# A change to a kernel

A Trainium2 kernel in Tile. Each change is traced through the code before it is run; then its result is given, and at the end why.

## The inputs

From the reference program:

~~~python
D_MODEL = 1024
BATCH = 1
SEQ = 512
DEPTH = 2
N_A_LAYERS = DEPTH // 2
N_B_LAYERS = DEPTH - N_A_LAYERS
D_SSM = D_MODEL
SSM_GROUP = 16
N_GROUPS = D_SSM // SSM_GROUP
STATE = 64
N_HEADS = 16
HEAD_DIM = 64
D_ATT = N_HEADS * HEAD_DIM
D_FF = 2816
CONV_W = 3
Q_BLOCK = 128
EPS = 1e-6
DT_MIN = 1e-3
DT_MAX = 1e-1
kernel_name = "yoco_s5_stickbreaking_convffn"
_drawn_inputs = setup_inputs
def setup_inputs(seed: int = 0) -> dict:
    key = jax.random.key(seed)
    ks = jax.random.split(key, 24)
    f32 = jnp.float32
    nrm = lambda k, shape, s: jax.random.normal(k, shape, f32) * s
    n_idx = jnp.arange(STATE, dtype=f32)
    return {
        "x": jax.random.normal(ks[0], (BATCH, SEQ, D_MODEL), f32),
        "norm_mix": 1.0 + nrm(ks[1], (DEPTH, D_MODEL), 0.02),
        "norm_ffn": 1.0 + nrm(ks[2], (DEPTH, D_MODEL), 0.02),
        "norm_kv": 1.0 + nrm(ks[3], (D_MODEL,), 0.02),
        "norm_final": 1.0 + nrm(ks[4], (D_MODEL,), 0.02),
        "ssm_w_in": nrm(ks[5], (N_A_LAYERS, D_MODEL, D_SSM), D_MODEL ** -0.5),
        "ssm_a_re": -0.5 * jnp.exp(nrm(ks[6], (N_A_LAYERS, N_GROUPS, STATE), 0.05)),
        "ssm_a_im": math.pi * n_idx + nrm(ks[7], (N_A_LAYERS, N_GROUPS, STATE), 0.01),
        "ssm_log_dt": jax.random.uniform(ks[8], (N_A_LAYERS, N_GROUPS), f32,
                                         minval=math.log(DT_MIN), maxval=math.log(DT_MAX)),
        "ssm_b_re": nrm(ks[9], (N_A_LAYERS, N_GROUPS, STATE, SSM_GROUP), (2 * SSM_GROUP) ** -0.5),
        "ssm_b_im": nrm(ks[10], (N_A_LAYERS, N_GROUPS, STATE, SSM_GROUP), (2 * SSM_GROUP) ** -0.5),
        "ssm_c_re": nrm(ks[11], (N_A_LAYERS, N_GROUPS, SSM_GROUP, STATE), (2 * STATE) ** -0.5),
        "ssm_c_im": nrm(ks[12], (N_A_LAYERS, N_GROUPS, SSM_GROUP, STATE), (2 * STATE) ** -0.5),
        "ssm_d": nrm(ks[13], (N_A_LAYERS, N_GROUPS, SSM_GROUP), 1.0),
        "ssm_w_glu": nrm(ks[14], (N_A_LAYERS, D_SSM, 2 * D_MODEL), D_SSM ** -0.5),
        "kv_w": nrm(ks[15], (D_MODEL, 2 * D_ATT), D_MODEL ** -0.5),
        "attn_w_q": nrm(ks[16], (N_B_LAYERS, D_MODEL, D_ATT), D_MODEL ** -0.5),
        "attn_w_o": nrm(ks[17], (N_B_LAYERS, D_ATT, D_MODEL), D_ATT ** -0.5),
        "ffn_w_up": nrm(ks[18], (DEPTH, D_MODEL, 2 * D_FF), D_MODEL ** -0.5),
        "ffn_conv_w": nrm(ks[19], (DEPTH, CONV_W, 1, D_FF), CONV_W ** -0.5),
        "ffn_conv_b": nrm(ks[20], (DEPTH, D_FF), 0.01),
        "ffn_w_down": nrm(ks[21], (DEPTH, D_FF, D_MODEL), D_FF ** -0.5),
    }
def setup_inputs(seed=0):
    import zlib
    import numpy as np
    out = dict(_drawn_inputs(seed))
    spreads = {}
    factors = {'norm_mix': 5.397,
     'norm_ffn': 2.792,
     'norm_kv': 5.365,
     'norm_final': 2.871,
     'ssm_a_re': 8.0,
     'ssm_b_re': 3.203,
     'ssm_b_im': 3.168,
     'ssm_c_re': 3.215,
     'ssm_c_im': 3.161,
     'ffn_conv_b': 8.0}
    for name, (base, spread) in spreads.items():
        noise = np.random.default_rng([zlib.crc32(name.encode()), seed]).standard_normal(out[name].shape)
        drawn = base * np.exp(spread * noise) if base else spread * noise
        out[name] = __import__('jax').numpy.asarray(drawn.astype(out[name].dtype))
    for name, factor in factors.items():
        out[name] = (out[name] * factor).astype(out[name].dtype)
    return out
~~~

## The kernel

This version passes the check below. Parts that the changes do not touch are left out, as marked.

~~~python
from contextlib import ExitStack
import concourse.bass as bass
import concourse.tile as tile
from concourse import mybir
from concourse._compat import with_exitstack
F32 = mybir.dt.float32
F32R = mybir.dt.float32r
I32 = mybir.dt.int32
AF = mybir.ActivationFunctionType
ALU = mybir.AluOpType
MUL, ADD, SUB, MAX, MIN = ALU.mult, ALU.add, ALU.subtract, ALU.max, ALU.min
PSUM = bass.MemoryType.PSUM
DRAM = bass.MemoryType.DRAM
P = 128
S = 512
KT = 8
NH = 16
FT = 22
FF_CHUNKS = ((0, 8), (8, 15), (15, 22))
EPS = 1e-6
AW = 22
TP = {"ta": 10, "tb": 6}
EARLY = 5
MAGIC = 12582912.0
NMIX0, NFFN0, NKV, NMIX1, NFFN1, NFIN = range(6)
def bc(ap, axis, shape):
    return ap.unsqueeze(axis).to_broadcast(shape)
@with_exitstack
def trunk(ctx: ExitStack, tc: tile.TileContext, A, out):
    nc = tc.nc
    V, SC, PE, GP = nc.vector, nc.scalar, nc.tensor, nc.gpsimd
    const = ctx.enter_context(tc.tile_pool(name="const", bufs=1))
    wp = ctx.enter_context(tc.tile_pool(name="wp", bufs=3))
    tp = ctx.enter_context(tc.tile_pool(name="tp", bufs=1))
    sm = ctx.enter_context(tc.tile_pool(name="sm", bufs=2))
    dr = ctx.enter_context(tc.tile_pool(name="dr", bufs=3, space=DRAM))
    cur = {}
    class Work:
        def __init__(self, name, space=None, **bufs):
            self.name, self.space, self.bufs = name, space, bufs
        def __enter__(self):
            kw = {"space": self.space} if self.space else {}
            self.pool = tc.tile_pool(name=self.name, bufs=1, **kw)
            cur["p" if self.space else "w"] = (self.pool.__enter__(), self.bufs)
        def __exit__(self, *a):
            self.pool.__exit__(*a)
    def Banks(name, **bufs):
        return Work(name, PSUM, **bufs)
    def T(name, dt=F32, tag=None):
        if tag in TP:
            return tp.tile([P, S], dt, tag=tag, name=name, bufs=TP[tag])
        pool, bufs = cur["w"]
        return pool.tile([P, S], dt, tag=tag, name=name, bufs=bufs[tag])
    def N(name, tag, bufs):
        return sm.tile([P, S], F32, tag=tag, name=name, bufs=bufs)
    def B(name, tag="b"):
        pool, bufs = cur["p"]
        return pool.tile([P, S], F32, tag=tag, name=name, bufs=bufs[tag])
    def mm(o, lhsT, rhs, start, stop):
        PE.matmul(o, lhsT=lhsT, rhs=rhs, start=start, stop=stop, skip_group_check=True)
    def stt(o, a, s, b, op0, op1, eng=None):
        (eng or V).scalar_tensor_tensor(out=o, in0=a, scalar=s, in1=b, op0=op0, op1=op1)
    def tt(o, a, b, op, eng=None):
        (eng or V).tensor_tensor(out=o, in0=a, in1=b, op=op)
    def ts(o, a, s1, s2=None, op0=MUL, op1=None):
        if s2 is None:
            V.tensor_scalar(out=o, in0=a, scalar1=s1, scalar2=None, op0=op0)
        else:
            V.tensor_scalar(out=o, in0=a, scalar1=s1, scalar2=s2, op0=op0, op1=op1)
    par = const.tile([P, 168], F32, name="par")
    nc.sync.dma_start(out=par, in_=A["par"])
    cst = par[:, 0:48].rearrange("p (i k) -> p i k", i=6)
    x = const.tile([P, KT, S], F32, name="x")
    for k in range(0, KT, 2):
        nc.sync.dma_start(out=x[:, k:k + 2], in_=A["xT"][:, k:k + 2])
    ident = const.tile([P, P], F32, name="ident")
    nc.scalar.dma_start(out=ident, in_=A["ident"])
    ones = const.tile([P, P], F32, name="ones")
    GP.memset(ones, 1.0)
    def gcol(i, k):
        return cst[:, i, k:k + 1]
    def load_split(src, cols, gain=None, name="w", dma=None):
        raw = wp.tile([P, 8 * P], F32, tag="raw", name=name + "r", bufs=3)[:, :cols * P]
        (dma or nc.sync).dma_start(out=raw, in_=src)
        if gain is not None:
            i, ks = gain if isinstance(gain, tuple) else (gain, slice(0, KT))
            g = cst[:, i, ks]
            n = ks.stop - ks.start
            r3 = raw.rearrange("p (k n) -> p k n", k=n)
            tt(r3, r3, bc(g, 2, [P, n, 8 * P // n]), MUL)
        hi = wp.tile([P, 8 * P], F32R, tag="hi", name=name + "h")[:, :cols * P]
        lo = wp.tile([P, 8 * P], F32R, tag="lo", name=name + "l")[:, :cols * P]
        SC.copy(out=hi, in_=raw)
        tt(lo, raw, hi, SUB)
        return hi, lo
    def gemm(bank, w, xs, k0=0, k1=KT):
        hi, lo = w
        for k in range(k0, min(k1, len(xs))):
            xh, xl = xs[k]
            c = slice(k * P, (k + 1) * P)
            mm(bank, hi[:, c], xh, k == 0, False)
            mm(bank, hi[:, c], xl, False, False)
            mm(bank, lo[:, c], xh, False, k == k1 - 1)
    def split_x(k, gain, perm=False):
        xk = x[:, k]
        tag = "ta" if k < 5 else "tb"
        h, l = T("xh", F32R, tag), T("xl", F32R, tag)
        ho, lo_ = h, l
# ... lines 109 to 112 left out
        if gain is None:
            SC.copy(out=ho, in_=xk)
            tt(lo_, xk, ho, SUB)
        else:
            SC.activation(out=ho, in_=xk, func=AF.Copy, scale=gcol(gain, k))
            stt(lo_, xk, gcol(gain, k), ho, MUL, SUB)
        return h, l
    def rstd(b, stag="st"):
        v = sm.tile([P, 4], F32, name="sv")
        ts(v, b[:, 0:4], 1.0 / 1024.0, EPS, MUL, ADD)
        it = sm.tile([P, 4], I32, name="si")
        ts(it, v.bitcast(I32), 1, op0=ALU.logical_shift_right)
        f = sm.tile([P, 4], F32, name="sf")
        V.tensor_copy(out=f, in_=it)
        yi = sm.tile([P, 4], I32, name="sy")
        ts(yi, f, -1.0, 1597463007.0, MUL, ADD)
        r = sm.tile([P, 4], F32, name="sr0")
        V.tensor_copy(out=r, in_=yi.bitcast(F32))
        for n in range(3):
            q = sm.tile([P, 4], F32, name="sq2")
            tt(q, r, r, MUL)
            stt(q, q, -0.5, v, MUL, MUL)
            r2 = sm.tile([P, 4], F32, name=f"sr{n + 1}")
            stt(r2, q, 1.5, r, ADD, MUL)
            r = r2
        dg = N("dg", "sq", 1)
        dg3 = dg.rearrange("p (a c) -> p a c", c=P)
        tt(dg3, bc(ident, 1, [P, 4, P]), bc(r, 2, [P, 4, P]), MUL)
        b2 = B("rbp", stag)
        mm(b2, ones, dg, True, True)
        rb = N("rb", "rb", 1)
        SC.copy(out=rb, in_=b2)
        return rb, r
    class Stat:
        def __init__(self):
            self.acc = None
        def add(self, k):
            sq = N("sq", "sq", 1) if self.acc is not None else N("acc", "acc", 1)
            SC.activation(out=sq, in_=x[:, k], func=AF.Square)
            if self.acc is None:
                self.acc = sq
            else:
                tt(self.acc, self.acc, sq, ADD)
        def finish(self, stag="st"):
            b = B("stat", stag)
            for i in range(4):
                mm(b[:, i:i + 1], self.acc[:, i * P:(i + 1) * P], ones[:, 0:1], True, True)
            return rstd(b, stag)
    def s5(st_next):
        with Banks("s5p", st=1, u=2, kk=1, bt=1, v=1, y=1, yt=1), \
                tc.tile_pool(name="s5", bufs=1) as sp, ExitStack() as wctx:
            def L(name, shape, bufs=None, dt=F32):
                return sp.tile([P] + shape, dt, name=name, **({"bufs": bufs} if bufs else {}))
            ldt, are, aim = par[:, 48:80], par[:, 80:112], par[:, 112:144]
            sd, eye16 = par[:, 144:152], par[:, 152:168]
            nid = L("nid", [P], dt=F32R)
            SC.activation(out=nid, in_=ident, func=AF.Copy, scale=-1.0)
            def T16(name, tag):
                return T(name, tag=tag).rearrange("p (a h) -> p a h", h=16)
            br, bi, ci = T16("br", "p"), T16("bi", "p"), T16("ci", "wv")
            cr = L("cr", [32, 16])
            def v4(t, a=4):
                return t.rearrange("p (a b) -> p a b", a=a)
            u8s, ys = [], []
            xs, sq, bus = [], [], []
            for k in range(KT):
                xg = T("xg", tag="ys")
                SC.activation(out=xg.rearrange("p (j c) -> p j c", j=8),
                              in_=x[:, k].rearrange("p (c j) -> p j c", j=8)[:, ::-1], func=AF.Copy,
                              scale=gcol(NMIX0, k))
                xs.append(xg)
            for k in range(KT):
                t = T("sq", tag="ys")
                SC.activation(out=t, in_=x[:, k], func=AF.Square)
                sq.append(t)
            wis = []
            def w_load(n, q):
                raw = wp.tile([P, 8 * P], F32, tag="raw", name="wi", bufs=3)
                q.dma_start(out=raw, in_=A["w_in"][n])
                wis.append(raw)
            w_load(0, GP)
            w_load(1, nc.sync)
            for t, n in ((br, "b_re"), (bi, "b_im"), (cr, "c_re"), (ci, "c_im")):
                nc.sync.dma_start(out=t, in_=A[n])
            w_load(2, nc.sync)
            def w_in(n):
                if n > 2:
                    w_load(n, GP)
                raw = wis[n]
                bu = B("u", "u")
                for k in range(KT):
                    mm(bu, raw[:, k * P:k * P + P], xs[k], k == 0, k == KT - 1)
                bus.append(bu)
            def u_out(n):
                u = T("u", tag="ta")
                tt(u.rearrange("p (j c) -> p j c", j=8), bus[n].rearrange("p (j c) -> p j c", j=8),
                   rb.rearrange("p (c j) -> p j c", j=8)[:, ::-1], MUL)
                us = dr.tile([8, 16, 8, 64], F32, tag="us", name="us")
                nc.sync.dma_start(out=us.rearrange("j h g c -> (h g) j c"), in_=u.rearrange("p (j c) -> p j c", j=8))
                u8 = T("u8", tag="ta")
                nc.sync.dma_start(out=u8, in_=us.rearrange("j h g c -> (j h) (g c)"))
                u8s.append(u8)
            w_in(0)
            bst = B("stat", "st")
            for k in range(KT):
                for i in range(4):
                    mm(bst[:, i:i + 1], sq[k][:, i * P:(i + 1) * P], ones[:, 0:1], k == 0 and i == 0, k == KT - 1)
            w_in(1)
            rb, _ = rstd(bst)
            u_out(0)
            u_out(1)
            small, blocks = [], []
            def s32(dt=F32):
                i = len(small)
                if i % 16 == 0:
                    blocks.append(T("small", tag=("rv", "xv", "y8")[i // 16]))
                small.append(blocks[-1][:, 32 * (i % 16):32 * (i % 16) + 32])
                return small[i] if dt == F32 else small[i].bitcast(dt)
            def op2(a, b, op):
                o = s32()
                tt(o, a, b, op)
                return o
            zc, k, r, p = s32(), s32(), s32(), s32()
            def exp_acc(z):
# ... lines 237 to 248 left out
                stt(o, p, 1.0, e.bitcast(F32), ADD, MUL)
                return o
            dt = exp_acc(ldt)
            mag = exp_acc(op2(are, dt, MUL))
# ... lines 253 to 278 left out
            ts(sg, sg, -1.0, 1.0, MUL, ADD)
            sq = op2(b0, sg, MUL)
            cq = op2(sg, sq, SUB)
            cosp = op2(op2(cs_, cq, MUL), op2(sn, sq, MUL), SUB)
            sinp = op2(op2(sn, cq, MUL), op2(cs_, sq, MUL), ADD)
            abr, abi = op2(mag, cosp, MUL), op2(mag, sinp, MUL)
            den = op2(op2(are, are, MUL), op2(aim, aim, MUL), ADD)
# ... lines 286 to 294 left out
            def cmul(xr, xi, yr, yi, o_r, o_i, tmp):
                ta, tb = tmp
                tt(ta, xr, yr, MUL)
                tt(tb, xi, yi, MUL)
                tt(o_r, ta, tb, SUB)
                tt(ta, xr, yi, MUL)
                tt(tb, xi, yr, MUL)
                tt(o_i, ta, tb, ADD)
            pwr, pwi, pws = L("pwr", [32, 9]), L("pwi", [32, 9]), L("pws", [32, 9])
            V.memset(pwr[:, :, 0], 1.0)
# ... lines 305 to 308 left out
            for lo, n in ((2, 1), (3, 2), (5, 4)):
                b_ = lo - 1
                sh = [P, 32, n]
                cmul(pwr[:, :, 1:1 + n], pwi[:, :, 1:1 + n],
                     pwr[:, :, b_:b_ + 1].to_broadcast(sh), pwi[:, :, b_:b_ + 1].to_broadcast(sh),
                     pwr[:, :, lo:lo + n], pwi[:, :, lo:lo + n], (pt1[:, :, :n], pt2[:, :, :n]))
            tt(pws, pwr, pwi, ADD)
            sh16 = [P, 32, 16]
            tmpa, tmpb, bbr, bbi = T16("tmpa", "bn"), T16("tmpb", "bn"), T16("bbr", "bt"), T16("bbi", "bt")
            cmul(br, bi, bc(fr, 2, sh16), bc(fi, 2, sh16), bbr, bbi, (tmpa, tmpb))
            bar, bad, bas = L("bar", [32, 16]), L("bad", [32, 16]), L("bas", [32, 16])
            cmul(bbr, bbi, bc(abr, 2, sh16), bc(abi, 2, sh16), bar, tmpb, (tmpa, bas))
            tt(bad, tmpb, bar, SUB)
            tt(bas, tmpb, bar, ADD)
            bdr, bdi = L("bdr", [32, 32]), L("bdi", [32, 32])
            GP.memset(bdr, 0.0)
            GP.memset(bdi, 0.0)
            for g2 in range(2):
                rows, cols = slice(64 * g2, 64 * g2 + 64), slice(g2, 32, 2)
                SC.copy(out=bdr[rows, :, cols], in_=bbr[rows])
                SC.copy(out=bdi[rows, :, cols], in_=bbi[rows])
            cdn, cs2 = L("cdn", [32, 16]), L("cs2", [32, 16])
            tt(cdn, cr, ci, SUB)
            tt(cs2, ci, cr, ADD)
            mg2 = op2(mag, mag, MUL)
            mg4 = op2(mg2, mg2, MUL)
            mg8 = L("mg8", [32])
            tt(mg8, mg4, mg4, MUL)
            rot = L("rot", [9, 2, 32])
            V.tensor_copy(out=rot[:, 0, 0], in_=cosp)
            V.tensor_copy(out=rot[:, 0, 1], in_=sinp)
            ra, rb_ = s32(), s32()
            for i in range(8):
# ... lines 342 to 345 left out
                stt(rot[:, i + 1, 1], er, 2.0, ei, MUL, MUL)
            tb = L("tb", [2, 32, 64])
            V.memset(tb[:, 0, :, 0:1], 1.0)
            V.memset(tb[:, 1, :, 0:1], 0.0)
            sp2 = wctx.enter_context(tc.tile_pool(name="s5w", bufs=2))
            sh8 = [P, 4, 8, 16]
            def v5(t):
                return t.rearrange("p (a e h) -> p a e h", a=4, e=8)
            def rotations(half):
                hp = slice(16 * half, 16 * half + 16)
                tbh = tb[:, :, hp]
                for lv in range(6):
                    n = 1 << lv
                    sh = [P, 2, 16, n]
                    q1, q2 = (wp.tile([P, 8 * P], F32, tag=t, name="tq")
                              .rearrange("p (r q c) -> p r q c", r=2, q=16)[:, :, :, :n] for t in ("hi", "lo"))
                    er, ei = rot[:, 3 + lv, 0], rot[:, 3 + lv, 1]
                    for q_, e_ in ((q1, er), (q2, ei)):
                        if lv < 5:
                            tt(q_, tbh[:, :, :, :n], e_[:, hp].unsqueeze(1).unsqueeze(3).to_broadcast(sh), MUL)
                        else:
                            for i in range(16):
                                SC.activation(out=q_[:, :, i], in_=tbh[:, :, i, :n], func=AF.Copy,
                                              scale=e_[:, 16 * half + i:16 * half + i + 1])
                    tt(tbh[:, 0, :, n:2 * n], q1[:, 0], q2[:, 1], SUB)
                    tt(tbh[:, 1, :, n:2 * n], q1[:, 1], q2[:, 0], ADD)
            unit = {}
            def operators(n):
                pr = slice(4 * n, 4 * n + 4)
                cmr, cmn = T("cmr", tag="tb"), T("cmn", tag="tb")
                k1, k2 = T("k1", tag="k"), T("k2", tag="k")
                tt(v5(k1), bc(cr[:, pr], 2, sh8), bc(pws[:, pr, 0:8], 3, sh8), MUL)
                tt(v5(k2), bc(cs2[:, pr], 2, sh8), bc(pwi[:, pr, 0:8], 3, sh8), MUL)
                tt(cmr, k1, k2, SUB)
                k3 = T("k3", tag="k")
                tt(v5(k3), bc(cdn[:, pr], 2, sh8), bc(pwr[:, pr, 0:8], 3, sh8), MUL)
                tt(cmn, k3, k1, SUB)
                bk = B("kk", "kk")
                for q in range(4):
                    o = bk[32 * q:32 * q + 32, 0:128]
                    mm(o, bdr[:, 4 * n + q], v4(cmr)[:, q], True, False)
                    mm(o, bdi[:, 4 * n + q], v4(cmn)[:, q], False, True)
                kx = sp2.tile([P, 240], F32, name="kx", bufs=1)
                GP.memset(kx[:, 0:112], 0.0)
                SC.copy(out=kx[:, 112:240], in_=bk[:, 0:128])
                stt(kx[:, 112:128], eye16, sd[:, n:n + 1], kx[:, 112:128], MUL, ADD)
                ksc = dr.tile([4, 8, 16, 2, 128], F32, tag="ks", name="ks")
                for q in range(4):
                    k0 = kx[32 * q:32 * q + 32, 0:128]
                    win = bass.AP(k0.tensor, k0.offset, [list(k0.ap[0]), [16, 8], [1, 128]])
                    nc.sync.dma_start(out=ksc[q].rearrange("i h g c -> (h g) i c"), in_=win)
                mt8 = sp2.tile([P, 8, 128], F32, name="m8")
                nc.sync.dma_start(out=mt8.rearrange("p (q g) c -> p q (g c)", q=4),
                                  in_=ksc.rearrange("q i h g c -> (i h) q (g c)"))
                bnr, bni = T("bnr", tag="bn"), T("bni", tag="bn")
                k1, k2, k3 = (T("k", tag="k") for _ in range(3))
                tt(v5(k1), bc(bar[:, pr], 2, sh8), bc(pws[:, pr, 0:8], 3, sh8), MUL)
                tt(v5(k2), bc(bas[:, pr], 2, sh8), bc(pwi[:, pr, 0:8], 3, sh8), MUL)
                tt(bnr, k1, k2, SUB)
                tt(v5(k3), bc(bad[:, pr], 2, sh8), bc(pwr[:, pr, 0:8], 3, sh8), MUL)
                tt(bni, k3, k1, ADD)
                bts = []
                for b_ in (bnr, bni):
                    pb = B("bt", "bt")
                    for q in range(4):
                        PE.transpose(v4(pb)[:, q], v4(b_)[:, q], ident)
                    bt = T("bts", tag="bt")
                    SC.copy(out=bt, in_=pb)
                    bts.append(bt)
                unit[n] = cmr, cmn, mt8, bts
            def states(n):
                pr = slice(4 * n, 4 * n + 4)
                u83 = v4(u8s[n], 8)
                bts = unit[n][3]
                vb = B("v", "v")
                vb4 = vb.rearrange("p (r q c) -> p r q c", r=2, q=4)
                for ri in range(2):
                    for q in range(4):
                        for g2 in range(2):
                            mm(vb4[64 * g2:64 * g2 + 64, ri, q],
                               v4(bts[ri])[:, q, 64 * g2:64 * g2 + 64], u83[:, 2 * q + g2], True, True)
                tc_, ts_ = tb[:, 0, pr].rearrange("p q c -> p (q c)"), tb[:, 1, pr].rearrange("p q c -> p (q c)")
                sh2 = [P, 2, 256]
                p1, p2 = T("p1", tag="p"), T("p2", tag="p")
                a1, a2 = v4(p1, 2), v4(p2, 2)
                tt(a1, v4(vb, 2), bc(tc_, 1, sh2), MUL)
                tt(a2, v4(vb, 2), bc(ts_, 1, sh2), MUL)
                wv = T("wv", tag="wv")
                tt(wv[:, 0:256], a1[:, 0], a2[:, 1], ADD)
                tt(wv[:, 256:512], a1[:, 1], a2[:, 0], SUB)
                rv = T("rv", tag="rv")
                m_ = sp2.tile([P, 256], F32, name="mt", bufs=1)
                m4 = v4(m_)
                GP.tensor_copy(out=m4, in_=bc(mg8[:, pr], 2, [P, 4, 64]))
                GP.memset(m4[:, :, 0:1].rearrange("p q o -> p (q o)"), 0.0)
                for ri in range(2):
                    c = slice(256 * ri, 256 * ri + 256)
                    V.tensor_tensor_scan(out=rv[:, c], data0=m_, data1=wv[:, c], initial=0.0, op0=MUL, op1=ADD)
                p1, p2 = T("p1", tag="p"), T("p2", tag="p")
                a1, a2 = v4(p1, 2), v4(p2, 2)
                tt(a1, v4(rv, 2), bc(tc_, 1, sh2), MUL)
                tt(a2, v4(rv, 2), bc(ts_, 1, sh2), MUL)
                xv = T("xv", tag="xv")
                xv4 = xv.rearrange("p (r q c) -> p r q c", r=2, q=4)
                GP.memset(xv4[:, :, :, 0:1].rearrange("p r q o -> p (r q) o"), 0.0)
                r1 = p1.rearrange("p (r q c) -> p r q c", r=2, q=4)
                r2_ = p2.rearrange("p (r q c) -> p r q c", r=2, q=4)
                tt(xv4[:, 0, :, 1:64], r1[:, 0, :, 0:63], r2_[:, 1, :, 0:63], SUB)
                tt(xv4[:, 1, :, 1:64], r1[:, 1, :, 0:63], r2_[:, 0, :, 0:63], ADD)
                unit[n] += (xv4,)
            def outputs(n):
                u83 = v4(u8s[n], 8)
                cmr, cmn, mt8, _, xv4 = unit.pop(n)
                yb = B("y", "y")
                yb3 = v4(yb)
                for q in range(4):
                    for g2 in range(2):
                        mm(yb3[64 * g2:64 * g2 + 64, q], u83[:, 2 * q + g2], mt8[:, 2 * q + g2], q == 0, False)
                for q in range(4):
                    for ri, cm in ((0, cmr), (1, cmn)):
                        for g2 in range(2):
                            rows = slice(64 * g2, 64 * g2 + 64)
                            mm(yb3[rows, q], xv4[rows, ri, q], v4(cm)[rows, q], False, ri == 1)
                y8 = T("y8", tag="y8")
                SC.activation(out=y8.rearrange("p (j q h) -> p q j h", q=4, j=8),
                              in_=yb.rearrange("p (q j h) -> p q j h", q=4, j=8), func=AF.Gelu_apprx_tanh)
                yt = B("yt", "yt")
                yt3 = v4(yt, 8)
                for j in range(8):
                    for g2 in range(2):
                        rows = slice(64 * g2, 64 * g2 + 64)
                        mm(yt3[rows, j], y8[rows, 64 * j:64 * j + 64], ident[rows, rows], j == 0, False)
                yh, yl = T("yh", F32R, "ys"), T("yl", F32R, "ys")
                SC.copy(out=yh, in_=yt)
                mm(yt, nid, yh, False, False)
                SC.copy(out=yl, in_=yt)
                ys.append((yh, yl))
            tags = ("u", "u", "st", "kk", "bt", "v", "y", "yt")
            halves = []
            def glu(i, k0, k1):
                if k0 == 0:
                    halves.append((load_split(A["w_glu"][i // 2, i % 2], 8, name="wv", dma=GP),
                                   B("gl", tags[i % 8])))
                w, b = halves[i]
                gemm(b, w, ys, k0=k0, k1=k1)
            operators(0)
            w_in(2)
            u_out(2)
            rotations(0)
            operators(1)
            for n in range(KT):
                states(n)
                outputs(n)
                if n + 3 < KT:
                    w_in(n + 3)
                    u_out(n + 3)
                if n == 1:
                    rotations(1)
                if n + 2 < KT:
                    operators(n + 2)
                if n == EARLY:
                    for i in range(3):
                        glu(i, 0, n)
                elif n > EARLY:
                    for i in range(3):
                        glu(i, n - 1, n)
            for n in range(KT):
                for i in (2 * n, 2 * n + 1):
                    if i < 3:
                        glu(i, KT - 1, KT)
                    else:
                        glu(i, 0, KT)
                bv, bg = halves[2 * n][1], halves[2 * n + 1][1]
                sg = T("sg", tag="k")
                SC.activation(out=sg, in_=bg, func=AF.Sigmoid)
                tt(sg, bv, sg, MUL)
                xn = x[:, n].rearrange("p (c j) -> p j c", j=8)
                tt(xn, xn, sg.rearrange("p (j c) -> p j c", j=8), ADD)
                st_next(n)
    def ffn(layer, prev, st_next):
        with Work(f"ff{layer}", a=24, g=2, acc=2, s=2, u=3), Banks(f"ffp{layer}", b=7, st=1):
            rb, _ = prev.st.finish()
            ffn_body(layer, prev.xs, rb, st_next)
    def ffn_body(layer, xs, rb, st_next):
        cw = const.tile([P, FT, 4], F32, name=f"cw{layer}")
        nc.scalar.dma_start(out=cw, in_=A["conv"][layer])
        for ci, (f0, f1) in enumerate(FF_CHUNKS):
            acts = []
            for f in range(f0, f1):
                wg = load_split(A["w_up"][layer, f, 0], 8, name="wg")
                bg = B("fg")
                gemm(bg, wg, xs)
                wu = load_split(A["w_up"][layer, f, 1], 8, name="wu")
                bu = B("fu")
                gemm(bu, wu, xs)
                g = T("g", tag="g")
                tt(g, bg, rb, MUL)
                acc = T("acc", tag="acc")
                SC.activation(out=acc, in_=g, func=AF.Identity, scale=cw[:, f, 2:3], bias=cw[:, f, 3:4])
                stt(acc[:, 1:], g[:, :S - 1], cw[:, f, 1:2], acc[:, 1:], MUL, ADD)
                stt(acc[:, 2:], g[:, :S - 2], cw[:, f, 0:1], acc[:, 2:], MUL, ADD)
                s = T("s", tag="s")
                SC.activation(out=s, in_=acc, func=AF.Silu)
                u = T("u", tag="u")
                tt(u, bu, rb, MUL)
                tt(u, u, s, MUL)
                ah, al = T("ah", F32R, "a"), T("al", F32R, "a")
                SC.copy(out=ah, in_=u)
                tt(al, u, ah, SUB)
                acts.append((ah, al))
            for n in range(KT):
                w = load_split(A["w_dn"][layer, n][:, f0 * P:f1 * P], f1 - f0, name="wd")
                bd = B("fd")
                gemm(bd, w, acts)
                tt(x[:, n], x[:, n], bd, ADD)
                if ci == len(FF_CHUNKS) - 1:
                    st_next(n)
    def attention(prev, st_next):
        with Work("att", aw=24, o=8, kq=10, kv=2), Banks("atp", z=6, d=2):
            rb, rtok = prev.st.finish("d")
            attention_body(prev.xs, rb, rtok, st_next)
    def attention_body(xs, rb, rtok, st_next):
        with tc.tile_pool(name="at", bufs=1) as ap:
            tri = ap.tile([P, P], F32R, name="tri")
            onr = ap.tile([P, P], F32R, name="onr")
            idr = ap.tile([P, P], F32R, name="idr")
            mkr = ap.tile([P, 2 * P], F32R, name="mkr")
            for t, n, wd in ((tri, "ntri", P), (onr, "nones", P), (idr, "ident", P), (mkr, "mask", 2 * P)):
                raw = T("cr", tag="kv")
                nc.scalar.dma_start(out=raw[:, 0:wd], in_=A[n])
                V.tensor_copy(out=t, in_=raw[:, 0:wd])
            lnexp = tc.keep_in_program_order(SC.preload_act_table_set("natural_log_exp_and_others"))
            def W2(name, dt=F32):
                return T(name, dt, "aw")
            def proj_kq(pair):
                kq[pair] = []
                for nm, gain, sc in (("w_k", NKV, 1.0), ("w_q", NMIX1, 0.125)):
                    w = load_split(A[nm][pair], 8, gain=gain, name=nm)
                    b = B(nm, "d")
                    gemm(b, w, xs, k1=4)
                    yield
                    gemm(b, w, xs, k0=4)
                    t = T("kq", tag="kv")
                    stt(t, b, sc, rb, MUL, MUL)
                    h, l = T("kqh", F32R, "kq"), T("kql", F32R, "kq")
                    SC.copy(out=h, in_=t)
                    tt(l, t, h, SUB)
                    kq[pair].append((h, l))
                    yield
            def proj_v(quad):
                ws = [load_split(A["w_v"][quad, i], 8, name="w_v",
                                 gain=(NKV, slice(4 * i, 4 * i + 4))) for i in range(2)]
                vv = vvs[quad] = ap.tile([P, 4, 4, P], F32R, tag="vv", name="vv", bufs=2)
                for half in range(2):
                    b = B("v", "d")
                    for a in range(2):
                        i = 2 * half + a
                        c = slice(i * P, i * P + P)
                        o = b[:, 256 * a:256 * a + 256]
                        for k, (xh, xl) in enumerate(xs):
# ... lines 606 to 628 left out
                def __init__(self, pair, e, ot):
                    self.pair, self.e, self.ot = pair, e, ot
                    self.rows = slice(64 * e, 64 * e + 64)
                def at(self, kb, skip=0):
                    i, c0 = place[kb]
                    return self.z[i][:, c0 + skip * P:c0 + width[kb]]
# ... lines 635 to 666 left out
                def cumulate(self):
                    for i, (wd, kbs) in enumerate(banks):
                        for l in self.L[i]:
                            mm(self.z[i][:, :wd], tri, l[:, :wd], False, False)
                            for kb in kbs:
                                c0 = place[kb][1]
                                src = l[:, c0:c0 + width[kb]]
                                for k0 in range(kb):
                                    mm(self.at(k0, kb - k0), onr, src, False, False)
                def weights(self):
                    self.w = []
                    for z, (wd, _) in zip(self.z, banks):
                        w, wh, wl = W2("w"), W2("wh", F32R), W2("wl", F32R)
                        with tc.issue_after(lnexp.ins):
                            SC.activation(out=wh[:, :wd], in_=z[:, :wd], func=AF.Exp)
                            SC.activation(out=w[:, :wd], in_=z[:, :wd], func=AF.Exp)
                        tt(wl[:, :wd], w[:, :wd], wh[:, :wd], SUB)
                        self.w.append((wh, wl))
# ... lines 685 to 699 left out
            def out_proj(n, k0, k1):
                if k0 == 0:
                    wos[n] = load_split(A["w_o"][n], 8, name="wo"), B("wo", "z" if n else "d")
                w, b = wos[n]
                gemm(b, w, osp, k0=k0, k1=k1)
# ... lines 705 to 720 left out
            def split_o(k):
                oh, ol = W2("oh", F32R), W2("ol", F32R)
                SC.copy(out=oh, in_=os_[k])
                tt(ol, os_[k], oh, SUB)
                osp.append((oh, ol))
# ... lines 726 to 733 left out
            def head(i):
                if i % 2 == 0:
                    os_.append(T("o", tag="o"))
                return Head(i // 2, i % 2, os_[-1])
# ... lines 738 to 761 left out
    class Next:
        def __init__(self, gain, split=True):
            self.st, self.gain, self.xs, self.split = Stat(), gain, [], split
        def __call__(self, n):
            self.st.add(n)
            if self.split:
                self.xs.append(split_x(n, self.gain))
# ... lines 769 to 790 left out
def _arrays(i):
    import numpy as np
    def units(w):
        k, n = w.shape
        return w.reshape(k // P, P, n // P, P).transpose(2, 1, 0, 3).reshape(n // P, P, k)
    def perm(n):
        return np.arange(n).reshape(8, 4, 2, 16).transpose(0, 2, 1, 3).reshape(-1)
    def states(a):
        return a.reshape(32, 2, 64, -1).transpose(1, 2, 0, 3).reshape(P, 32, -1)
    g = np.stack([i["norm_mix"][0], i["norm_ffn"][0], i["norm_kv"], i["norm_mix"][1], i["norm_ffn"][1], i["norm_final"]])
# ... lines 801 to 812 left out
    eye16 = np.tile(np.repeat(np.eye(16, dtype=np.float32), 2, axis=0), (4, 1))
# ... lines 814 to 818 left out
    a["mask"] = np.tile(np.tril(np.ones((P, P), np.float32)) * np.float32(-1e30), (1, 2))
# ... lines 820 to 829 left out
def kernel(**inputs):
# ... lines 831 to 835 left out
    for name, a in _arrays({k: _np.asarray(v) for k, v in inputs.items()}).items():
        arrays[f"in_{name}"] = a
        aps[name] = nc.dram_tensor(f"in_{name}", a.shape, mybir.dt.from_np(a.dtype), kind="ExternalInput").ap()
    out = nc.dram_tensor("out_y", (P, KT, S), F32, kind="ExternalOutput").ap()
# ... lines 840 to 845 left out
~~~

## The check

Each version is built for the chip and then run in the instruction-level simulator with its race detector on. The run must end, and the outputs must be finite and agree with the reference within bounds. A version can fail by a data race, a semaphore race, a deadlock, NaN or inf, wrong values, a read of memory that it has not written, or a refusal by the build. The simulator fills memory that was never written with NaN and refuses most reads of bytes that still belong to an earlier tile. Tile gives a tile its slot at its first write; tiles of one tag take their slots in the order in which the code first writes them, while other ready work may be reordered; a deadlock over slots is found when the kernel is built.

## Change 1, to the kernel above

~~~diff
--- before.py
+++ after.py
@@ -8,6 +8,7 @@
 I32 = mybir.dt.int32
 AF = mybir.ActivationFunctionType
 ALU = mybir.AluOpType
+E = mybir.EngineType
 MUL, ADD, SUB, MAX, MIN = ALU.mult, ALU.add, ALU.subtract, ALU.max, ALU.min
 PSUM = bass.MemoryType.PSUM
 DRAM = bass.MemoryType.DRAM
@@ -20,7 +21,7 @@
 EPS = 1e-6
 AW = 22
 TP = {"ta": 10, "tb": 6}
-EARLY = 5
+PRE = (3, 8, 8, 4, 4, 4)
 MAGIC = 12582912.0
 NMIX0, NFFN0, NKV, NMIX1, NFFN1, NFIN = range(6)
 def bc(ap, axis, shape):
@@ -163,6 +164,8 @@
                 tc.tile_pool(name="s5", bufs=1) as sp, ExitStack() as wctx:
             def L(name, shape, bufs=None, dt=F32):
                 return sp.tile([P] + shape, dt, name=name, **({"bufs": bufs} if bufs else {}))
+            order = ExitStack()
+            order.enter_context(tc.manual_schedule(engines={E.PE, E.DVE, E.Activation}))
             ldt, are, aim = par[:, 48:80], par[:, 80:112], par[:, 112:144]
             sd, eye16 = par[:, 144:152], par[:, 152:168]
             nid = L("nid", [P], dt=F32R)
@@ -176,15 +179,15 @@
             u8s, ys = [], []
             xs, sq, bus = [], [], []
             for k in range(KT):
+                t = T("sq", tag="ys")
+                SC.activation(out=t, in_=x[:, k], func=AF.Square)
+                sq.append(t)
+            for k in range(KT):
                 xg = T("xg", tag="ys")
                 SC.activation(out=xg.rearrange("p (j c) -> p j c", j=8),
                               in_=x[:, k].rearrange("p (c j) -> p j c", j=8)[:, ::-1], func=AF.Copy,
                               scale=gcol(NMIX0, k))
                 xs.append(xg)
-            for k in range(KT):
-                t = T("sq", tag="ys")
-                SC.activation(out=t, in_=x[:, k], func=AF.Square)
-                sq.append(t)
             wis = []
             def w_load(n, q):
                 raw = wp.tile([P, 8 * P], F32, tag="raw", name="wi", bufs=3)
@@ -195,14 +198,28 @@
             for t, n in ((br, "b_re"), (bi, "b_im"), (cr, "c_re"), (ci, "c_im")):
                 nc.sync.dma_start(out=t, in_=A[n])
             w_load(2, nc.sync)
-            def w_in(n):
-                if n > 2:
-                    w_load(n, GP)
-                raw = wis[n]
-                bu = B("u", "u")
-                for k in range(KT):
-                    mm(bu, raw[:, k * P:k * P + P], xs[k], k == 0, k == KT - 1)
-                bus.append(bu)
+            def steps():
+                for n in range(KT):
+                    if n > 2:
+                        w_load(n, GP)
+                    bu = B("u", "u")
+                    for k in range(KT):
+                        mm(bu, wis[n][:, k * P:k * P + P], xs[k], k == 0, k == KT - 1)
+                        if k == KT - 1:
+                            bus.append(bu)
+                        yield
+                for k in range(KT - 1):
+                    while len(ys) <= k:
+                        yield
+                    for i in range(3):
+                        glu(i, k, k + 1)
+                        yield
+                while True:
+                    yield
+            def fill(n):
+                for _ in range(n):
+                    next(pe)
+            pe = steps()
             def u_out(n):
                 u = T("u", tag="ta")
                 tt(u.rearrange("p (j c) -> p j c", j=8), bus[n].rearrange("p (j c) -> p j c", j=8),
@@ -212,15 +229,14 @@
                 u8 = T("u8", tag="ta")
                 nc.sync.dma_start(out=u8, in_=us.rearrange("j h g c -> (j h) (g c)"))
                 u8s.append(u8)
-            w_in(0)
+            def evac():
+                while len(u8s) < len(bus):
+                    u_out(len(u8s))
             bst = B("stat", "st")
             for k in range(KT):
                 for i in range(4):
                     mm(bst[:, i:i + 1], sq[k][:, i * P:(i + 1) * P], ones[:, 0:1], k == 0 and i == 0, k == KT - 1)
-            w_in(1)
-            rb, _ = rstd(bst)
-            u_out(0)
-            u_out(1)
+            fill(PRE[0])
             small, blocks = [], []
             def s32(dt=F32):
                 i = len(small)
@@ -313,6 +329,8 @@
                      pwr[:, :, b_:b_ + 1].to_broadcast(sh), pwi[:, :, b_:b_ + 1].to_broadcast(sh),
                      pwr[:, :, lo:lo + n], pwi[:, :, lo:lo + n], (pt1[:, :, :n], pt2[:, :, :n]))
             tt(pws, pwr, pwi, ADD)
+            rb, _ = rstd(bst)
+            fill(PRE[1])
             sh16 = [P, 32, 16]
             tmpa, tmpb, bbr, bbi = T16("tmpa", "bn"), T16("tmpb", "bn"), T16("bbr", "bt"), T16("bbi", "bt")
             cmul(br, bi, bc(fr, 2, sh16), bc(fi, 2, sh16), bbr, bbi, (tmpa, tmpb))
@@ -327,6 +345,7 @@
                 rows, cols = slice(64 * g2, 64 * g2 + 64), slice(g2, 32, 2)
                 SC.copy(out=bdr[rows, :, cols], in_=bbr[rows])
                 SC.copy(out=bdi[rows, :, cols], in_=bbi[rows])
+            evac()
             cdn, cs2 = L("cdn", [32, 16]), L("cs2", [32, 16])
             tt(cdn, cr, ci, SUB)
             tt(cs2, ci, cr, ADD)
@@ -370,7 +389,7 @@
                     tt(tbh[:, 0, :, n:2 * n], q1[:, 0], q2[:, 1], SUB)
                     tt(tbh[:, 1, :, n:2 * n], q1[:, 1], q2[:, 0], ADD)
             unit = {}
-            def operators(n):
+            def op_c(n):
                 pr = slice(4 * n, 4 * n + 4)
                 cmr, cmn = T("cmr", tag="tb"), T("cmn", tag="tb")
                 k1, k2 = T("k1", tag="k"), T("k2", tag="k")
@@ -380,6 +399,9 @@
                 k3 = T("k3", tag="k")
                 tt(v5(k3), bc(cdn[:, pr], 2, sh8), bc(pwr[:, pr, 0:8], 3, sh8), MUL)
                 tt(cmn, k3, k1, SUB)
+                unit[n] = [cmr, cmn]
+            def kk(n):
+                cmr, cmn = unit[n]
                 bk = B("kk", "kk")
                 for q in range(4):
                     o = bk[32 * q:32 * q + 32, 0:128]
@@ -397,6 +419,9 @@
                 mt8 = sp2.tile([P, 8, 128], F32, name="m8")
                 nc.sync.dma_start(out=mt8.rearrange("p (q g) c -> p q (g c)", q=4),
                                   in_=ksc.rearrange("q i h g c -> (i h) q (g c)"))
+                unit[n].append(mt8)
+            def op_b(n):
+                pr = slice(4 * n, 4 * n + 4)
                 bnr, bni = T("bnr", tag="bn"), T("bni", tag="bn")
                 k1, k2, k3 = (T("k", tag="k") for _ in range(3))
                 tt(v5(k1), bc(bar[:, pr], 2, sh8), bc(pws[:, pr, 0:8], 3, sh8), MUL)
@@ -404,17 +429,18 @@
                 tt(bnr, k1, k2, SUB)
                 tt(v5(k3), bc(bad[:, pr], 2, sh8), bc(pwr[:, pr, 0:8], 3, sh8), MUL)
                 tt(bni, k3, k1, ADD)
+                unit[n].append((bnr, bni))
+            def bt_(n):
                 bts = []
-                for b_ in (bnr, bni):
+                for b_ in unit[n].pop():
                     pb = B("bt", "bt")
                     for q in range(4):
                         PE.transpose(v4(pb)[:, q], v4(b_)[:, q], ident)
                     bt = T("bts", tag="bt")
                     SC.copy(out=bt, in_=pb)
                     bts.append(bt)
-                unit[n] = cmr, cmn, mt8, bts
-            def states(n):
-                pr = slice(4 * n, 4 * n + 4)
+                unit[n].append(bts)
+            def v_(n):
                 u83 = v4(u8s[n], 8)
                 bts = unit[n][3]
                 vb = B("v", "v")
@@ -424,6 +450,14 @@
                         for g2 in range(2):
                             mm(vb4[64 * g2:64 * g2 + 64, ri, q],
                                v4(bts[ri])[:, q, 64 * g2:64 * g2 + 64], u83[:, 2 * q + g2], True, True)
+                unit[n][3] = vb
+            def rot_in(n):
+                pr = slice(4 * n, 4 * n + 4)
+                vb = unit[n][3]
+                m_ = sp2.tile([P, 256], F32, name="mt", bufs=1)
+                m4 = v4(m_)
+                SC.copy(out=m4, in_=bc(mg8[:, pr], 2, [P, 4, 64]))
+                GP.memset(m4[:, :, 0:1].rearrange("p q o -> p (q o)"), 0.0)
                 tc_, ts_ = tb[:, 0, pr].rearrange("p q c -> p (q c)"), tb[:, 1, pr].rearrange("p q c -> p (q c)")
                 sh2 = [P, 2, 256]
                 p1, p2 = T("p1", tag="p"), T("p2", tag="p")
@@ -433,11 +467,13 @@
                 wv = T("wv", tag="wv")
                 tt(wv[:, 0:256], a1[:, 0], a2[:, 1], ADD)
                 tt(wv[:, 256:512], a1[:, 1], a2[:, 0], SUB)
+                unit[n][3] = wv, m_
+            def scan(n):
+                pr = slice(4 * n, 4 * n + 4)
+                tc_, ts_ = tb[:, 0, pr].rearrange("p q c -> p (q c)"), tb[:, 1, pr].rearrange("p q c -> p (q c)")
+                sh2 = [P, 2, 256]
+                wv, m_ = unit[n][3]
                 rv = T("rv", tag="rv")
-                m_ = sp2.tile([P, 256], F32, name="mt", bufs=1)
-                m4 = v4(m_)
-                GP.tensor_copy(out=m4, in_=bc(mg8[:, pr], 2, [P, 4, 64]))
-                GP.memset(m4[:, :, 0:1].rearrange("p q o -> p (q o)"), 0.0)
                 for ri in range(2):
                     c = slice(256 * ri, 256 * ri + 256)
                     V.tensor_tensor_scan(out=rv[:, c], data0=m_, data1=wv[:, c], initial=0.0, op0=MUL, op1=ADD)
@@ -452,15 +488,19 @@
                 r2_ = p2.rearrange("p (r q c) -> p r q c", r=2, q=4)
                 tt(xv4[:, 0, :, 1:64], r1[:, 0, :, 0:63], r2_[:, 1, :, 0:63], SUB)
                 tt(xv4[:, 1, :, 1:64], r1[:, 1, :, 0:63], r2_[:, 0, :, 0:63], ADD)
-                unit[n] += (xv4,)
-            def outputs(n):
+                unit[n][3] = xv4
+            def y_in(n):
                 u83 = v4(u8s[n], 8)
-                cmr, cmn, mt8, _, xv4 = unit.pop(n)
+                mt8 = unit[n][2]
                 yb = B("y", "y")
                 yb3 = v4(yb)
                 for q in range(4):
                     for g2 in range(2):
                         mm(yb3[64 * g2:64 * g2 + 64, q], u83[:, 2 * q + g2], mt8[:, 2 * q + g2], q == 0, False)
+                unit[n].append(yb)
+            def y_state(n):
+                cmr, cmn, _, xv4, yb = unit.pop(n)
+                yb3 = v4(yb)
                 for q in range(4):
                     for ri, cm in ((0, cmr), (1, cmn)):
                         for g2 in range(2):
@@ -469,6 +509,8 @@
                 y8 = T("y8", tag="y8")
                 SC.activation(out=y8.rearrange("p (j q h) -> p q j h", q=4, j=8),
                               in_=yb.rearrange("p (q j h) -> p q j h", q=4, j=8), func=AF.Gelu_apprx_tanh)
+                return y8
+            def y_turn(y8):
                 yt = B("yt", "yt")
                 yt3 = v4(yt, 8)
                 for j in range(8):
@@ -477,6 +519,8 @@
                         mm(yt3[rows, j], y8[rows, 64 * j:64 * j + 64], ident[rows, rows], j == 0, False)
                 yh, yl = T("yh", F32R, "ys"), T("yl", F32R, "ys")
                 SC.copy(out=yh, in_=yt)
+                return yt, yh, yl
+            def y_low(yt, yh, yl):
                 mm(yt, nid, yh, False, False)
                 SC.copy(out=yl, in_=yt)
                 ys.append((yh, yl))
@@ -488,27 +532,49 @@
                                    B("gl", tags[i % 8])))
                 w, b = halves[i]
                 gemm(b, w, ys, k0=k0, k1=k1)
-            operators(0)
-            w_in(2)
-            u_out(2)
+            op_c(0)
+            fill(PRE[2])
+            evac()
+            kk(0)
+            op_b(0)
+            fill(PRE[3])
+            bt_(0)
             rotations(0)
-            operators(1)
+            evac()
+            v_(0)
+            op_c(1)
+            fill(PRE[4])
+            kk(1)
+            op_b(1)
+            fill(PRE[5])
+            bt_(1)
+            evac()
             for n in range(KT):
-                states(n)
-                outputs(n)
-                if n + 3 < KT:
-                    w_in(n + 3)
-                    u_out(n + 3)
+                more = n + 2 < KT
+                rot_in(n)
+                fill(2)
+                y_in(n)
+                scan(n)
+                fill(2)
+                y8 = y_state(n)
+                if n + 1 < KT:
+                    v_(n + 1)
+                if more:
+                    op_c(n + 2)
+                fill(1)
+                yy = y_turn(y8)
+                if more:
+                    kk(n + 2)
+                y_low(*yy)
+                fill(1)
+                if more:
+                    op_b(n + 2)
+                    bt_(n + 2)
+                evac()
                 if n == 1:
                     rotations(1)
-                if n + 2 < KT:
-                    operators(n + 2)
-                if n == EARLY:
-                    for i in range(3):
-                        glu(i, 0, n)
-                elif n > EARLY:
-                    for i in range(3):
-                        glu(i, n - 1, n)
+            fill(32)
+            order.close()
             for n in range(KT):
                 for i in (2 * n, 2 * n + 1):
                     if i < 3:
~~~

### Trace

1. The diff in order.
- `E = mybir.EngineType` is added, and `EARLY` gives way to `PRE = (3, 8, 8, 4, 4, 4)`.
- `tc.manual_schedule(engines={E.PE, E.DVE, E.Activation})` is opened in `s5` and closed by `order.close()` after `fill(32)`.
- The `sq` tiles are now written before the `xg` tiles, both in tag `ys`.
- `w_in(n)` becomes the generator `steps()`. It gives one matmul per `next` over 8 units in bank tag `u`, then one `glu(i, k, k + 1)` per `next`.
- `evac()` issues `u_out` for every finished `bus` entry.
- `rstd(bst)` moves behind the `pws` arithmetic.
- `operators` splits into `op_c`, `kk`, `op_b` and `bt_`. `states` splits into `v_`, `rot_in` and `scan`. `outputs` splits into `y_in`, `y_state`, `y_turn` and `y_low`.
- The `m_` fill moves from GpSimd to ScalarE.
- The main loop is rewritten with `fill(2)`, `fill(2)`, `fill(1)`, `fill(1)` and one `evac()` per trip.

2. Names. `steps` calls `glu`, which is defined before any step reaches it. `rb` is first used in the first `evac()`, after `rb, _ = rstd(bst)`. `unit[n]` is built as `[cmr, cmn]`, then mt8, then the bn pair, which `unit[n].pop()` replaces by `bts`. Index 3 next becomes `vb`, then `(wv, m_)`, then `xv4`, and `yb` is appended. `y_in` appends `yb` at index 4 before `scan` rewrites index 3, and the five-way unpack in `y_state` matches.

3. The new ScalarE operand. `SC.copy(out=m4, in_=bc(mg8[:, pr], 2, [P, 4, 64]))` reads SBUF `mg8`, written by `tt(mg8, mg4, mg4, MUL)`, and writes SBUF. The GpSimd memset of column 0 follows on the same tile, and Tile orders it. `mt` has one slot: the writer in trip n+1 comes after the scans of trip n in the code, so the slot frees.

4. `st` bank (1 slot). `bst` is read by the first `ts` of `rstd`, and `rbp` then takes the slot. `fill(3)` in between touches only `u`. PE runs `bst`, three w_in steps, then `rbp`, and DVE reaches the `ts` without needing later PE work. This closes.

5. Step counts. The fills before the loop total 3, 11, 19, 23, 27, 31. Unit n of w_in occupies steps 8n+1 to 8n+8. The question is whether the first write of each new `u` tile comes after the `u_out` that frees its slot, given `u=2`.
- u(2) starts at step 17, inside `fill(PRE[2])`. `u_out(0)` was issued in the evac at count 11. Good.
- u(3) starts at step 25. `u_out(1)` was issued at count 19. Good.
- At count 31 w_in(2) is complete (step 24), so evac gives `u_out(2)`. u(4) starts at step 33 in trip 0. Good.

6. Loop trips add 6 each.
- Trip 0 runs steps 32-37. w_in(3) ends at 40-8=32, and the final evac gives `u_out(3)`.
- Trip 1 runs 38-43. u(5) starts at 41, after `u_out(3)`, and evac gives `u_out(4)`.
- Trip 2 runs 44-49. u(6) starts at 49, after `u_out(4)`, and evac gives `u_out(5)`.
- Trip 3 runs 50-55 and completes no unit.
- Trip 4 runs 56-61. u(7) starts at 57, after `u_out(5)`. w_in(6) ended at 56, so evac gives `u_out(6)`.

The u8 reads also line up: `v_(5)` in trip 4 uses `u8s[5]`, and `v_(6)` in trip 5 uses `u8s[6]`.

7. `ys` slots. The count is set in lines left out; 16 would hold both sets of eight. With 16, pairs 0 to 3 take the eight `sq` slots and pair 4 needs `xs[0]` and `xs[1]`. At `y_turn` in trip 4 the count is 60, so w_in(7) has read `xs[0]` to `xs[3]`. Those slots are free for `yh` and `yl`. This one is sound.

8. Trip 5, n = 5, starts at count 61.
- `rot_in(5)`, then `fill(2)`: steps 62 and 63.
- `y_in(5)`, `scan(5)`, then `fill(2)`: step 64 is w_in(7) k = 7 with `bus.append(bu)`. Step 65 enters the second loop with `len(ys)` = 5, so `while len(ys) <= k` is false for k = 0 and `glu(0, 0, 1)` runs. Its bank is `B("gl", tags[0])`, tag `u`, and it takes the slot released by `u_out(6)`.
- `y_state(5)`, `v_(6)`, `op_c(7)`, then `fill(1)`: step 66 is `glu(1, 0, 1)`, bank `tags[1]`, again tag `u`.

The two `u` slots are now held by gl(0), live until the final loop, and u(7). The only reader of u(7) is `u_out(7)`, which no evac has issued yet. The next `evac()` stands at the end of trip 5.

9. Could `u_out(7)` still run while PE waits at gl(1)? It is a DVE `tt`. Between `fill(1)` and `evac()` the code has:
- `y_turn(y8)`: PE matmuls into `yt`, then an ACT copy.
- `kk(7)`, since `more` is 5 + 2 < 8: PE `mm(o, bdr[:, 4 * n + q], ...)` into `bk`, ACT `SC.copy(out=kx[:, 112:240], in_=bk[:, 0:128])`, then DVE `stt(kx[:, 112:128], eye16, sd[:, n:n + 1], kx[:, 112:128], MUL, ADD)`.
- `y_low`, `fill(1)`, `op_b(7)` and `bt_(7)`.

All three engines are named in `manual_schedule`, so each keeps the code's order. The DVE `stt` precedes `u_out(7)`. It needs the ACT copy, which needs the `kk(7)` matmuls, and those stand on PE behind the gl(1) matmul.

10. The cycle is therefore: gl(1) matmul (PE) → release of u(7) → `u_out(7)` (DVE) → `stt` on `kx` (DVE, earlier) → `SC.copy` of `bk` (ACT) → `kk(7)` matmuls (PE) → gl(1) matmul. The Trainium skill's PSUM page gives eight banks. `Banks` spends all of them as 1+2+1+1+1+1+1, so tag `u` has exactly two.

11. Would the old order have met this? In the old code `w_in(7)` and `u_out(7)` were issued in trip 4, before the first `glu` in trip 5. Ready work could also pass a blocked matmul. Both safeguards are gone here.

12. Remaining places.
- `tb` has 6 slots and three units of two.
- `m8` has 2 slots, and `kk(n + 2)` follows `y_in(n)`, its last reader.
- `hi` and `lo` are used by `rotations(1)` at n = 1, well before the glu loads at steps 65 to 67, and three weights fit three slots.
- gl(2) takes `st`, free since `rbp` was copied.

None adds an earlier failure.

13. Weighing. The data values look preserved, and no unordered access was found. The slot cycle on tag `u` in trip 5 is certain once the three engines keep program order, which is the plain reading of `manual_schedule`. It should surface while the kernel is built, ahead of any numeric comparison. The remaining doubt is only what that call really enforces. The forecast is a deadlock.

Verdict before the run: it deadlocks (chance of passing: 7 in 100).

### Result

The version deadlocked.

~~~text
DeadlockException: Deadlock detected!
Tile xv_1790 (needed by I-1791, InstMemset from kernel.py::486) is waiting for a slot of tag 'xv' (without tag= or offset=, a tile's tag is its name) of pool 's5t' (bufs=1); all of that tag's slots are held by xv_1685.
Tile gl_1567 (needed by I-1568, InstMatmult from kernel.py::61) is waiting for a slot of tag 'u' of pool 's5p' (bufs=2); all of that tag's slots are held by gl_1512, u_1330.
Tile wvr_1957 (needed by I-1958, InstDMACopy from kernel.py::85) is waiting for a slot of tag 'raw' of pool 'wp' (bufs=3); all of that tag's slots are held by wvr_1613, wvr_1884, wvr_1926.
If the tiles on a line above must be live at the same time, raise bufs= for their tag or give some of them another tag.
  line 906, in kernel: with tile.TileContext(nc) as tc:
~~~

## Trying a fix

Steps 8 to 10 found it: `gl_1567` is gl(1), its slots of tag `u` held by `gl_1512`, gl(0), and `u_1330`, u(7). The `xv` and `raw` lines follow from it. `u_out(7)` must precede the `stt` of `kk(7)` on DVE, and an `evac()` before the `fill(1)` that starts gl(1) puts it there.

~~~diff
--- before.py
+++ after.py
@@ -562,4 +562,5 @@
                 if more:
                     op_c(n + 2)
+                evac()
                 fill(1)
                 yy = y_turn(y8)
~~~

`u_out(7)` now stands on DVE before the `stt` of `kk(7)` and needs only matmul step 64, already ahead on PE, so gl(1) gets its bank. The evac at the end of each trip stays for unit 5, which ends at step 48. Tag `ta` with 10 slots holds the earlier `u` and `u8` tiles. The risk left is a slot fault after trip 5 or a wrong value that the deadlock hid. Chance of passing: 84 in 100.

The patched version passed the check.

The run confirms that the build orders every instruction and the outputs pass; the patched version was not run on a chip. It does not test which trips need the added `evac()`. The patch cures the fault for the check and keeps the change. It fixes `u_out` of units 3, 4, 6 and 7 earlier on DVE, giving up their later place. "needs only matmul step 64" is too narrow: `u_out` also reads `rb`, which was ready. `while len(ys) <= k` still ignores `u8s`, so other `PRE` counts could need a guard there.

## Why change 1 failed

A tile that waits for a slot needs the last reader of the old tile to be reachable. Under `manual_schedule`, if that reader is on an engine named in the call, everything ahead of it on its own engine must be reachable too. That the call holds PE, DVE and ACT to code order is read from its name and fits the message. Before the change, the last `u_out` stood ahead of the first `glu` in the code, and no such call held the engines to it.

On a chip. The build stops while the instructions are being ordered, so no program exists and nothing reaches a chip.

The trace in hindsight. The forecast held, and by the right cause. Steps 8 to 10 decided it. The fills recount to 3, 11, 19, 23, 27, 31 and then six per trip. Step 7 assumed 16 `ys` slots, a count that stands in lines left out, and steps 9 and 13 took program order on the three engines from the name of the call. The failing result supports that order. The pass of the patched version fits step 12, which named no second fault, but does not give the `ys` count.

To carry over. When a generator interleaves matmuls under a fixed engine order, count its steps trip by trip. For each first write that takes a reused slot, in PSUM or SBUF, check that the instruction freeing the slot, and every instruction ahead of it on its own engine, does not depend on work queued behind that write.
